# A change to a kernel

A Trainium2 kernel in Tile. Each change is traced through the code before it is run; then its result is given, and at the end why.

## The inputs

From the reference program:

~~~python
D_MODEL = 1024
BATCH = 1
SEQ = 512
DEPTH = 2
N_MIXERS = 2
N_ATTN_LAYERS = (DEPTH + 1) // 2
N_MLSTM_LAYERS = DEPTH // 2
DIL_CONFIGS = ((128, 1), (512, 4), (2048, 16))
N_GROUPS = len(DIL_CONFIGS)
ATTN_HEADS = 8
ATTN_HEAD_DIM = 128
ATTN_WIDTH = ATTN_HEADS * ATTN_HEAD_DIM
ATTN_IN_WIDTH = N_GROUPS * 3 * ATTN_WIDTH
ROT_DIM = ATTN_HEAD_DIM // 4
ROPE_THETA = 500000.0
BLOCK = 128
MLSTM_HEADS = 8
MLSTM_QK_DIM = D_MODEL // 2 // MLSTM_HEADS
MLSTM_V_DIM = D_MODEL // MLSTM_HEADS
QK_WIDTH = MLSTM_HEADS * MLSTM_QK_DIM
MLSTM_IN_WIDTH = 2 * QK_WIDTH + 2 * D_MODEL + 2 * MLSTM_HEADS
MLSTM_CHUNK = 64
CONV_WIDTH = 4
D_FF = -(-8 * D_MODEL // (3 * 256)) * 256
RMS_EPS = 1e-6
kernel_name = 'hybrid_dilated_attn_mlstm'
_drawn_inputs = setup_inputs
def setup_inputs(seed: int = 0) -> dict:
    key = jax.random.key(seed)
    ks = jax.random.split(key, 20)
    def dense(k, shape, fan_in):
        return jax.random.normal(k, shape, jnp.float32) * (fan_in ** -0.5)
    def gain(k, shape):
        return 1.0 + 0.05 * jax.random.normal(k, shape, jnp.float32)
    x = jax.random.normal(ks[0], (BATCH, SEQ, D_MODEL), jnp.float32)
    offset = jax.random.randint(ks[1], (BATCH, 1), 0, 4096, dtype=jnp.int32)
    positions = offset + jnp.arange(SEQ, dtype=jnp.int32)[None, :]
    return {
        'x': x,
        'positions': positions,
        'attn_norm': gain(ks[2], (N_ATTN_LAYERS, D_MODEL)),
        'attn_w_in': dense(ks[3], (N_ATTN_LAYERS, D_MODEL, ATTN_IN_WIDTH), D_MODEL),
        'attn_w_out': dense(ks[4], (N_ATTN_LAYERS, ATTN_WIDTH, D_MODEL), ATTN_WIDTH),
        'mlstm_norm': gain(ks[5], (N_MLSTM_LAYERS, D_MODEL)),
        'mlstm_w_in': dense(ks[6], (N_MLSTM_LAYERS, D_MODEL, MLSTM_IN_WIDTH), D_MODEL),
        'mlstm_conv_w': dense(ks[7], (N_MLSTM_LAYERS, CONV_WIDTH, 2 * QK_WIDTH), CONV_WIDTH),
        'mlstm_conv_b': 0.02 * jax.random.normal(ks[8], (N_MLSTM_LAYERS, 2 * QK_WIDTH), jnp.float32),
        'mlstm_ig_bias': 0.1 * jax.random.normal(ks[9], (N_MLSTM_LAYERS, MLSTM_HEADS), jnp.float32),
        'mlstm_fg_bias': 3.0 + 0.1 * jax.random.normal(ks[10], (N_MLSTM_LAYERS, MLSTM_HEADS), jnp.float32),
        'mlstm_head_gain': gain(ks[11], (N_MLSTM_LAYERS, D_MODEL)),
        'mlstm_w_out': dense(ks[12], (N_MLSTM_LAYERS, D_MODEL, D_MODEL), D_MODEL),
        'ffn_norm': gain(ks[13], (DEPTH, D_MODEL)),
        'ffn_w_in': dense(ks[14], (DEPTH, D_MODEL, 2 * D_FF), D_MODEL),
        'ffn_w_out': dense(ks[15], (DEPTH, D_FF, D_MODEL), D_FF),
        'final_norm': gain(ks[16], (D_MODEL,)),
    }
def setup_inputs(seed=0):
    import zlib
    import numpy as np
    out = dict(_drawn_inputs(seed))
    spreads = {}
    factors = {'attn_norm': 2.711,
     'mlstm_conv_b': 4.767,
     'mlstm_ig_bias': 200.0,
     'mlstm_fg_bias': 32.08,
     'mlstm_head_gain': 5.13}
    for name, (base, spread) in spreads.items():
        noise = np.random.default_rng([zlib.crc32(name.encode()), seed]).standard_normal(out[name].shape)
        drawn = base * np.exp(spread * noise) if base else spread * noise
        out[name] = jnp.asarray(drawn.astype(out[name].dtype))
    for name, factor in factors.items():
        out[name] = (out[name] * factor).astype(out[name].dtype)
    return out
~~~

## The kernel

This version passes the check below. Parts that the changes do not touch are left out, as marked.

~~~python
import itertools
import math
from contextlib import ExitStack, nullcontext
import numpy as np
import concourse.bass as bass
import concourse.tile as tile
from concourse import mybir
from concourse._compat import with_exitstack
F32 = mybir.dt.float32
F32R = mybir.dt.float32r
I32 = mybir.dt.int32
AF = mybir.ActivationFunctionType
ALU = mybir.AluOpType
AX = mybir.AxisListType
P = 128
SEQ = 512
D = 1024
KC = D // P
TB = SEQ // P
HEADS = 8
D_FF = 2816
FC = D_FF // P
EPS = 1e-6
NEG = -1e30
QK_SCALE = 128.0 ** -0.5
TWO_PI = 2.0 * math.pi
ROUND = 1.5 * 2.0 ** 23
# ... lines 28 to 30 left out
RUN_AT = (2, 3, 5, 10)
LAST_AT = (2, 4)
STACK_AT = (9, 11, 14, 16)
HEAD_AT = ((9, 11, 13), (10, 13, 15), (12, 15, 17), (13, 16, 18), (15, 18, 19), (16, 19, 21), (18, 21, 22), (19, 21, 23))
W_BUFS = 3
SPLITS = [(0, 0), (0, 1), (1, 0)]
K_ID, K_MB, K_INV, K_SGN, K_MT, K_MA, K_M1, K_M2, K_G, K_END = (
    0, 128, 132, 133, 134, 262, 518, 646, 774, 902)
def shape_constants():
# ... lines 40 to 52 left out
    c[:, K_INV] = np.tile(inv, 8)
# ... lines 54 to 60 left out
):
# ... lines 62 to 64 left out
    def pool(stack, name, **kw):
        return stack.enter_context(tc.tile_pool(name=name, bufs=1, **kw))
    cp = pool(ctx, "const")
    xp = pool(ctx, "act")
    wp = pool(ctx, "w")
    ps = pool(ctx, "psum", space=bass.MemoryType.PSUM)
    cst = cp.tile([P, K_MA], F32, name="cst")
    ident = cst[:, K_ID:K_ID + P]
    mask_causal_t = cst[:, K_MT:K_MT + P]
    nc.sync.dma_start(cst[:, :K_MT], consts[:, :K_MT])
    attn_rows = cp.tile([KC, P], F32, name="attn_rows")
    nc.gpsimd.dma_start(attn_rows, attn_norm.rearrange("a (r p) -> (a r) p", p=P))
    ones = cp.tile([P, 1], F32, name="ones")
    nc.vector.memset(ones, 1.0)
    ones_r = cp.tile([P, P], F32R, name="ones_r")
    nc.vector.tensor_copy(ones_r, ones.to_broadcast([P, P]))
    idle_w = xp.tile([P, SEQ], F32R, tag="xl%d" % (KC - 1), name="idle_w")
    nc.vector.tensor_copy(idle_w, ones.to_broadcast([P, SEQ]))
    idle_ps = ps.tile([P, 512], F32, tag="t", name="idle", bufs=1)
    def idle(n):
        for i in range(n):
            nc.tensor.matmul(idle_ps, ones_r, idle_w, start=True, stop=True)
    idle(10)
    cols = cp.tile([P, 80], F32, name="cols")
    rows = cp.tile([80 - KC, P], F32, name="rows")
    row_of = {"attn": 0}
    def load_rows():
        r0 = KC
        for key, src in (
            ("mlstm", mlstm_norm[0:1]), ("ffn", ffn_norm), ("head", mlstm_head_gain[0:1]),
            ("convb", mlstm_conv_b[0:1]), ("convw", mlstm_conv_w[0]),
        ):
            flat = src.rearrange("a (r p) -> (a r) p", p=P)
            n = flat.shape[0]
            row_of[key] = r0
            nc.gpsimd.dma_start(rows[r0 - KC:r0 - KC + n, :], flat)
            r0 += n
    def transpose_rows():
        tp = ps.tile([P, 512], F32, tag="t", name="rowsT", bufs=1)
        nc.tensor.transpose(tp[:, :80 - KC], rows, ident[:80 - KC, :80 - KC])
        nc.vector.tensor_copy(cols[:, KC:], tp[:, :80 - KC])
    def col(key, i):
        return cols[:, row_of[key] + i:row_of[key] + i + 1]
# ... lines 108 to 110 left out
    def defer(n, fn):
        later.append((tick[0] + n, next(order), fn))
    def advance():
        tick[0] += 1
        run_deferred(lambda t: t <= tick[0])
    def run_deferred(due=lambda t: True):
        while True:
            ready = sorted((e for e in later if due(e[0])), key=lambda e: e[:2])
            if not ready:
                return
            later.remove(ready[0])
            ready[0][2]()
    fence = [None]
    def last_on(engine):
        for ins in reversed(nc.cur_bb.bb.instructions):
            if ins.engine == engine:
                return ins
    def last_on_pe():
        return last_on(mybir.EngineType.PE)
    def run(*fns):
        n0 = len(nc.cur_bb.bb.instructions)
        with tc.issue_after(last_on_pe()):
            for fn in fns:
                fn()
        end = last_on_pe()
        for ins in nc.cur_bb.bb.instructions[n0:]:
            if ins.engine == end.engine and ins is not end:
                tc.add_manual_dep(end, ins.name, mybir.DependencyInfo(
                    mybir.DependencyClass.NoSync, mybir.DependencyReason.DATA), reason="run")
        fence[0] = end
    def fenced():
        return tc.issue_after(fence[0]) if fence[0] is not None else nullcontext()
    def acc_tile(name):
        return ps.tile([P, 512], F32, tag="acc", name=name, bufs=3)
    def rsqrt_newton(tp_pool, v, n, name, y=None):
        if y is None:
            y = tp_pool.tile([P, n], F32, tag="rs_y%d" % n, name=name + "_y", bufs=2)
        a = tp_pool.tile([P, n], F32, tag="rs_a%d" % n, name=name + "_a", bufs=2)
        nc.vector.tensor_single_scalar(a.bitcast(I32), v.bitcast(I32), 1, op=ALU.arith_shift_right)
        nc.vector.tensor_scalar(y.bitcast(I32), a.bitcast(I32), -1, 0x5F3759DF, op0=ALU.mult, op1=ALU.add)
        for _ in range(3):
            nc.vector.scalar_tensor_tensor(a, y, -0.5, y, op0=ALU.mult, op1=ALU.mult)
            nc.vector.tensor_tensor(a, a, v, op=ALU.mult)
            nc.vector.scalar_tensor_tensor(y, a, 1.5, y, op0=ALU.add, op1=ALU.mult)
        return y
    def load_chunk(src, shape, name):
        n = int(np.prod(shape[1:]))
        view = lambda t: t[:, :n].rearrange("p (a b) -> p a b", a=shape[1])
        raw = wp.tile([P, 1024], F32, tag="wraw", name=name + "_w", bufs=W_BUFS)
        nc.sync.dma_start(view(raw), src)
        return raw, n, view, name
    def split_chunk(chunk):
        raw, n, view, name = chunk
        hi = wp.tile([P, 1024], F32R, tag="whi", name=name + "_h", bufs=W_BUFS)
        lo = wp.tile([P, 1024], F32R, tag="wlo", name=name + "_l", bufs=W_BUFS)
        nc.scalar.activation(hi[:, :n], raw[:, :n], AF.Copy)
        nc.vector.tensor_tensor(lo[:, :n], raw[:, :n], hi[:, :n].bitcast(F32), op=ALU.subtract)
        return view(hi), view(lo)
    def split_weights(src, shape, name):
        return split_chunk(load_chunk(src, shape, name))
    def weight_chunk(w2d, ch, c0, n, name):
        src = w2d[ch * 4 * P:(ch * 4 + n) * P, c0:c0 + 256].rearrange("(k p) n -> p k n", p=P)
        return load_chunk(src, [P, n, 256], name)
    def split_act(hi, lo, src, gain):
        if gain is None:
            nc.scalar.activation(hi, src, AF.Copy)
            nc.vector.tensor_tensor(lo, src, hi.bitcast(F32), op=ALU.subtract)
        else:
            nc.scalar.activation(hi, src, AF.Copy, scale=gain)
            nc.vector.scalar_tensor_tensor(lo, src, gain, hi.bitcast(F32), op0=ALU.mult, op1=ALU.subtract)
    def x_tiles(name):
        hi = [xp.tile([P, SEQ], F32R, tag="xh%d" % k, name="%s_h%d" % (name, k)) for k in range(KC)]
        lo = [xp.tile([P, SEQ], F32R, tag="xl%d" % k, name="%s_l%d" % (name, k)) for k in range(KC)]
        return hi, lo
    def multiply(acc, whl, pairs, ch, m, nk, ks=None):
        for k in ks or range(min(4, nk - 4 * ch)):
            kk = 4 * ch + k
            for a, b in SPLITS:
                nc.tensor.matmul(
                    acc, whl[a][:, k, m * P:(m + 1) * P], pairs[b][kk],
                    start=(kk == 0 and (a, b) == SPLITS[0]),
                    stop=(kk == nk - 1 and (a, b) == SPLITS[-1]))
    def project(pairs, w2d, c0, nk, evac, name, hook=None, ready=()):
        acc = [acc_tile("%s_%d" % (name, m)) for m in range(2)]
        for ch in range((nk + 3) // 4):
            n = min(4, nk - 4 * ch)
            whl = ready.pop(0) if ready else split_chunk(weight_chunk(w2d, ch, c0, n, "%s_k%d" % (name, ch)))
            for m in range(2):
                with fenced():
                    multiply(acc[m], whl, pairs, ch, m, nk)
                if 4 * ch + n == nk and hook is None:
                    evac(m, acc[m])
            if 4 * ch + n == nk and hook is not None:
                hook()
                for m in range(2):
                    evac(m, acc[m])
            advance()
    def project_tokens(pairs, w2d, c0, evac, name, tok=lambda t, tb: t[:, tb * P:(tb + 1) * P]):
        acc = [acc_tile("%s_%d" % (name, m)) for m in range(2)]
        for ch in range(KC // 4):
            whl = split_chunk(weight_chunk(w2d, ch, c0, 4, "%s_k%d" % (name, ch)))
            for m in range(2):
                with fenced():
                    for i, k in itertools.product(range(2), range(4)):
                        kk = ch * 4 + k
                        for a, b in SPLITS:
                            nc.tensor.matmul(
                                acc[m][:, i * 256:(i + 1) * 256],
                                tok(pairs[a][kk], 2 * m + i), whl[b][:, k, :],
                                start=(kk == 0 and i == 0 and (a, b) == SPLITS[0]),
                                stop=(kk == KC - 1 and (a, b) == SPLITS[-1]),
                                skip_group_check=True)
                if ch == KC // 4 - 1:
                    evac(m, acc[m])
            advance()
    def transpose_into(dst_ps, i, src, n=P):
        nc.tensor.transpose(dst_ps[:, i * n:(i + 1) * n], src, ident)
    def inverse_rms(v, name, box=None, then=None):
        r = npl.tile([P, TB], F32, tag="rtok", name=name + "r", bufs=2)
        rbc = npl.tile([P, SEQ], F32, tag="rbc", name=name + "rbc")
        parts = {}
        def finish():
            nc.vector.tensor_scalar(v, v, 1.0 / D, EPS, op0=ALU.mult, op1=ALU.add)
            rsqrt_newton(npl, v, TB, name + "r", r)
            rhl = npl.tile([P, 2, TB], F32R, tag="rhl", name=name + "rhl", bufs=2)
            nc.vector.tensor_copy(rhl[:, 0], r)
            nc.vector.tensor_tensor(rhl[:, 1], r, rhl[:, 0].bitcast(F32), op=ALU.subtract)
            for part in range(2):
                dg = parts[part] = npl.tile([P, SEQ], F32R, tag=("ssum", "sq")[part], name=name + "dg",
                                               bufs=1 + part)
                for tb in range(TB):
                    nc.vector.tensor_scalar(dg[:, tb * P:(tb + 1) * P], ident,
                                            rhl[:, part, tb:tb + 1].bitcast(F32), None, op0=ALU.mult)
        def hook():
            bp = ps.tile([P, 512], F32, tag="t", name=name + "bc", bufs=1)
            for part in range(2):
                nc.tensor.matmul(bp, ones_r, parts[part], start=(part == 0), stop=(part == 1))
            nc.vector.tensor_copy(rbc, bp)
            if then is not None:
                then(bp)
# ... lines 251 to 258 left out
    h = [hp.tile([P, SEQ], F32, tag="h", name="h%d" % k, bufs=KC + 1) for k in range(KC)]
    with ExitStack() as actx:
        ap = pool(actx, "attn")
        dp = pool(actx, "scratch", space=bass.MemoryType.DRAM)
        R = 32
        mask_part = cst[:, K_MB:K_MB + 4]
        acst = ap.tile([P, K_END - K_MA], F32, name="acst")
        part = lambda at, w: acst[:, at - K_MA:at - K_MA + w]
        mask_band, mask_causal, mask_dil, perm = part(K_MA, 2 * P), part(K_M1, P), part(K_M2, P), part(K_G, P)
        cosn, sinn = (ap.tile([R, SEQ], F32, tag="pt", name=nm, bufs=2) for nm in ("cosn", "sinn"))
        sinr = ap.tile([R, SEQ], F32, name="sinr")
        posi = ap.tile([P, SEQ], I32, tag="rt", name="posi", bufs=2)
        nc.scalar.dma_start(posi.rearrange("(c r) s -> c r s", c=4)[:, 0], positions[0:1].to_broadcast([4, SEQ]))
        warm = cp.tile([P, 1], F32, name="warm")
        nc.scalar.activation(warm, ones[:, 0:1], AF.Sin)
        tmp = ap.tile([P, 2, SEQ], F32, tag="vf", name="angles")
        ang, n, sn, cs = (tmp[:, 0, i * P:(i + 1) * P] for i in range(4))
        def rope_turns():
            nc.vector.memset(n, 0.0)
            for c in range(4):
                s = slice(32 * c, 32 * c + 1)
                nc.vector.tensor_copy(n[s], posi[s].rearrange("p (j c) -> p c j", c=4)[:, c])
            nc.vector.stream_shuffle(ang, n, [0] * 32)
            nc.vector.tensor_scalar(ang, ang, cst[:, K_INV:K_INV + 1], None, op0=ALU.mult)
            nc.vector.tensor_scalar(n, ang, 1.0 / TWO_PI, ROUND, op0=ALU.mult, op1=ALU.add)
        def rope_angles():
            nc.vector.tensor_scalar(n, n, ROUND, None, op0=ALU.subtract)
            for c in (C1, C2, C3):
                nc.vector.scalar_tensor_tensor(ang, n, -c, ang, op0=ALU.mult, op1=ALU.add)
            nc.vector.tensor_scalar(ang, ang, math.pi, -math.pi, op0=ALU.min, op1=ALU.max)
        def rope_tables():
            nc.scalar.activation(sn, ang, AF.Sin)
            nc.scalar.activation(cs, ang, AF.Sin, scale=0.5)
            nc.vector.tensor_scalar(sn, sn, cst[:, K_SGN:K_SGN + 1], None, op0=ALU.mult)
            nc.vector.scalar_tensor_tensor(cs, cs, -2.0, cs, op0=ALU.mult, op1=ALU.mult)
            nc.vector.tensor_scalar(cs, cs, 1.0, None, op0=ALU.add)
            for c in range(4):
                s = slice(32 * c, 32 * c + 32)
                nc.gpsimd.tensor_copy(sinn[:, c * P:(c + 1) * P], sn[s])
                nc.gpsimd.tensor_copy(cosn[:, c * P:(c + 1) * P], cs[s])
        def tok_tile(name):
            return ap.tile([P, 2, SEQ], F32, tag="qk", name=name, bufs=6)
        xtok = ap.tile([P, TB, D], F32, tag="heads", name="x_tok")
        raws = [wp.tile([P, 1024], F32, tag="wraw", name="first%d_w" % i, bufs=W_BUFS) for i in range(2)]
# ... lines 303 to 311 left out
        pair = x_tiles("xa")
        banks = [("s", 2), ("s", 2), ("acc", 3), ("acc", 3), ("acc", 3), ("t", 1), ("s", 2), ("s", 2)]
        xps = {}
        def behind(fn, *args, engine=mybir.EngineType.PE):
            with tc.issue_after(last_on(engine)):
                fn(*args)
        def x_in(k):
            tag, bufs = banks[k]
            tp = xps[k] = ps.tile([P, 512], F32, tag=tag, name="xT%d" % k, bufs=bufs)
            for tb in range(TB):
                transpose_into(tp, tb, xtok[:, tb, k * P:(k + 1) * P])
            split_act(pair[0][k], pair[1][k], tp, col("attn", k))
        def gains():
            tp = ps.tile([P, 512], F32, tag="acc", name="arT", bufs=3)
            nc.tensor.transpose(tp[:, :KC], attn_rows, ident[:KC, :KC])
            nc.vector.tensor_copy(cols[:, :KC], tp[:, :KC])
        def x_keep(k):
            if k < 4:
                nc.vector.tensor_copy(h[k], xps[k])
            else:
                nc.scalar.activation(h[k], xps[k], AF.Copy)
        his = [wp.tile([P, 1024], F32R, tag="whi", name="first%d_h" % i, bufs=W_BUFS) for i in range(2)]
        los = [wp.tile([P, 1024], F32R, tag="wlo", name="first%d_l" % i, bufs=W_BUFS) for i in range(2)]
        facc = [ps.tile([P, 512], F32, tag="o", name="a0g0q_%d" % m, bufs=2) for m in range(2)]
        def first_split(q):
            hi, lo = piece(his, q), piece(los, q)
            nc.scalar.activation(hi, piece(raws, q), AF.Copy)
            nc.vector.tensor_tensor(lo, piece(raws, q), hi.bitcast(F32), op=ALU.subtract)
        def first_mm(q):
            hi, lo = piece(his, q), piece(los, q)
            for m in range(2):
                for k in range(2):
                    kk = 2 * q + k
                    for a, b in SPLITS:
                        w = (hi, lo)[a][:, k * 256 + m * P:k * 256 + (m + 1) * P]
                        nc.tensor.matmul(facc[m], w, pair[b][kk],
                                         start=(kk == 0 and (a, b) == SPLITS[0]),
                                         stop=(kk == KC - 1 and (a, b) == SPLITS[-1]))
        ready = []
        ss2 = ap.tile([P, 2, TB], F32, name="x_ss")
        def squares(hf):
            for tb in range(TB):
                sq = ap.tile([P, 512], F32, tag="v", name="x_sq", bufs=3)
                nc.scalar.activation(sq, xtok[:, tb, hf * 512:(hf + 1) * 512], AF.Square,
                                     accum_out=ss2[:, hf, tb:tb + 1])
        ACT, DVE = mybir.EngineType.Activation, mybir.EngineType.DVE
        def both(fn, *args):
            with tc.issue_after(last_on(ACT)):
                behind(fn, *args, engine=DVE)
        def x_quarter(q):
            for k in (2 * q, 2 * q + 1):
                behind(x_in, k)
# ... lines 364 to 385 left out
        for ch in range(2):
            both(lambda: ready.append(split_chunk(weight_chunk(w_in, ch, D, 4, "a0g0k_k%d" % ch))))
        behind(squares, 1, engine=ACT)
        v = npl.tile([P, TB], F32, tag="rs_v4", name="xv", bufs=2)
# ... lines 390 to 392 left out
        rbc, rtok, bc_hook = inverse_rms(v, "x", box, then=lambda bp: rope_scale(bp))
# ... lines 394 to 397 left out
        rnat = ap.tile([P, TB], F32, name="rnat")
        def natural_rstd():
            ex = ap.tile([P, TB, 4], F32, name="rnat_ex")
            nc.vector.tensor_tensor(ex, rtok.unsqueeze(2).to_broadcast([P, TB, 4]),
                                    mask_part.unsqueeze(1).to_broadcast([P, TB, 4]), op=ALU.mult)
            tp = ps.tile([P, 512], F32, tag="t", name="rnat_ps", bufs=1)
            nc.tensor.matmul(tp[:, :16], perm, ex.rearrange("p b c -> p (b c)"), start=True, stop=True)
            ex2 = ap.tile([P, 4, TB], F32, name="rnat_ex2")
            nc.vector.tensor_tensor(ex2, tp[:, :16].rearrange("p (b c) -> p c b", b=TB),
                                    mask_part.unsqueeze(1).to_broadcast([P, 4, TB]), op=ALU.mult)
            nc.vector.tensor_reduce(rnat, ex2, axis=AX.X, op=ALU.add)
        defer(4, natural_rstd)
        defer(5, transpose_rows)
        def by_block(t):
            return t.rearrange("p (c b j) -> p b c j", c=4, b=TB)
        def in_order(t):
            return t.rearrange("p (b c j) -> p b c j", c=4, b=TB)
        def rope_scale(bp):
            nc.vector.tensor_tensor(sinr, bp[:R], sinn, op=ALU.mult)
            nc.vector.tensor_tensor(rbc[:R], bp[:R], cosn, op=ALU.mult)
        shift = [(k + 16) % 32 for k in range(32)]
        def rope_part(sh, m, acc):
            nc.vector.stream_shuffle(sh[:, m, :], acc[:R], shift)
        def rotate(t, sh, blocks):
            nc.vector.tensor_tensor(sh, sh, sinr.unsqueeze(1).to_broadcast([R, 2, SEQ]), op=ALU.mult)
            if blocks:
                for i in range(2):
                    nc.vector.tensor_tensor(in_order(t[:R, i]), in_order(t[:R, i]), by_block(sh[:, i]), op=ALU.add)
            else:
                nc.vector.tensor_tensor(t[:R], t[:R], sh, op=ALU.add)
        o_all = []
        def o_head(k):
            if not o_all:
                o_all.append(ap.tile([P, HEADS, SEQ], F32, tag="heads", name="oT"))
            return o_all[0][:, k]
        def attention_pair(pr):
            nm = "a%d" % pr
            mx = ap.tile([P, 2, 2, 4], F32, tag="mx", name=nm + "mx", bufs=2)
            nb = ap.tile([P, 2, 2, 4], F32, tag="nb", name=nm + "nb", bufs=2)
            dn = ap.tile([P, 2, 2, 4], F32, tag="dn", name=nm + "dn", bufs=2)
            own = ap.tile([P, 2, 2, 2, 4], F32, tag="own", name=nm + "own", bufs=2)
            oth = ap.tile([P, 2, 2, 2, 4], F32, tag="oth", name=nm + "oth", bufs=2)
            p = [ap.tile([P, 15, P], F32, tag="p", name="%sp%d" % (nm, i), bufs=3) for i in range(2)]
            p0, p12 = [t[:, :7] for t in p], [t[:, 7:] for t in p]
            pts, vt, weight = {}, [], []
            def score_bank(i, name):
                return ps.tile([P, 512], F32, tag="so"[i], name=name, bufs=2)
# ... lines 445 to 494 left out
            def exchange():
                ex = ap.tile([P, 2, 2, 2, 4, 4], F32, tag="ex", name=nm + "ex")
# ... lines 497 to 501 left out
                xps = ps.tile([P, 512], F32, tag="t", name=nm + "xps", bufs=1)
                nc.tensor.matmul(xps[:, :P], perm, ex.rearrange("p s o i b c -> p (s o i b c)"), start=True, stop=True)
                ex2 = ap.tile([P, 8, 4, 4], F32, tag="ex2", name=nm + "ex2")
# ... lines 505 to 510 left out
            def joint():
                exchange()
                cf = ap.tile([P, 16], F32, tag="cf", name=nm + "cf", bufs=2)
                ee = ap.tile([P, 2, 16], F32, tag="ee", name=nm + "ee", bufs=2)
# ... lines 515 to 526 left out
            def weigh(i):
                cf4 = weight[0]
                for b in range(4):
                    pb = max(2 * b - 1, 0)
                    blk = p0[i][:, pb:2 * b + 1, :].rearrange("p a b -> p (a b)")
                    nc.vector.tensor_scalar(blk, blk, cf4[:, 0, i, b:b + 1], None, op0=ALU.mult)
                for c in range(4):
                    blk = p12[i].rearrange("p (g c) k -> p c g k", g=2)[:, c]
                    nc.vector.tensor_scalar(blk, blk, cf4[:, 1, i, c:c + 1], None, op0=ALU.mult)
            def turn():
                for i in range(2):
                    tp = ps.tile([P, 512], F32, tag="s", name=nm + "vT", bufs=2)
                    for b in range(TB):
                        transpose_into(tp, b, vf0[:, i, b * P:(b + 1) * P])
                    for b in range(TB):
                        nc.scalar.activation(v0[:, b, i * P:(i + 1) * P], tp[:, b * P:(b + 1) * P], AF.Copy,
                                             scale=rnat[:, b:b + 1])
            def transposes(i):
                t = ap.tile([P, 4, 15, R], F32, tag="p", name=nm + "pB", bufs=3)
                nc.vector.transpose(t.rearrange("p b n i -> p n b i"), p[i])
                d = pts[i] = dp.tile([4, R, 4, 15 * R], F32, tag="d", name=nm + "pD", bufs=2)
                for a in range(4):
                    nc.gpsimd.dma_start(d.rearrange("b j a x -> a j b x")[a],
                                        t[R * a:R * (a + 1)].rearrange("p b n i -> p b (n i)"))
            def bring(i):
                pt = ap.tile([P, 4, 15, R], F32, tag="pt", name=nm + "pT", bufs=2)
                nc.gpsimd.dma_start(pt.rearrange("p a n i -> p (a n i)"), pts[i].rearrange("b j a x -> (b j) (a x)"))
                pts[i] = pt
            def values(i, out=None):
                pt = pts[i]
                hs = slice(i * P, (i + 1) * P)
                op = ps.tile([P, 512], F32, tag="o", name=nm + "o", bufs=2)
# ... lines 559 to 574 left out
            for g in range(3):
# ... lines 576 to 578 left out
                for part in range(2):
                    t = tok_tile("%sg%d_%s" % (nm, g, "qk"[part]))
                    sh = ap.tile([R, 2, SEQ], F32, tag="rt", name="rot", bufs=2)
                    def evac(m, acc, t=t, sh=sh, g=g):
                        if g == 0:
                            nc.vector.tensor_tensor(in_order(t[:, m]), by_block(acc), by_block(rbc), op=ALU.mult)
                        else:
                            nc.vector.tensor_tensor(t[:, m], acc, rbc, op=ALU.mult)
                        rope_part(sh, m, acc)
                    start = pr == 0 and g == 0 and part == 0
                    if start:
                        def first_evac(evac=evac):
                            bc_hook()
                            for m in range(2):
                                evac(m, facc[m])
# ... lines 594 to 613 left out
            for g in range(3):
                v = ap.tile([P, TB, 256], F32, tag="v", name="%sv%d" % (nm, g), bufs=3)
                vt.append(v)
                def evac_v(m, acc, v=v):
                    for i in range(2):
                        tb = 2 * m + i
                        nc.scalar.activation(v[:, tb, :], acc[:, i * 256:(i + 1) * 256], AF.Copy,
                                             scale=rtok[:, tb:tb + 1])
                if g == 0:
                    vf0, v0 = ap.tile([P, 2, SEQ], F32, tag="vf", name=nm + "vf"), v
                    def evac_f(m, acc, vf=vf0):
                        nc.scalar.activation(in_order(vf[:, m]), by_block(acc), AF.Copy)
# ... lines 626 to 631 left out
        pair = x_tiles("ao")
        for k in range(HEADS - 2):
            split_act(pair[0][k], pair[1][k], o_head(k), None)
        def add_to_h(c):
            def evac(m, acc):
                nc.vector.tensor_tensor(h[2 * c + m], acc, h[2 * c + m], op=ALU.add)
            return evac
        def out_project(pairs, w2d, nk, name, first=0, end=KC // 2):
            for c in range(first, end):
                project(pairs, w2d, c * 256, nk, add_to_h(c), "%s%d" % (name, c))
        assert not later
        acc = [[acc_tile("awo0_%d" % m) for m in range(2)],
               [ps.tile([P, 512], F32, tag="s", name="awo1_%d" % m, bufs=2) for m in range(2)]]
        def out_part(c, whl, ch, ks=None, last=False):
            for m in range(2):
                with fenced():
                    multiply(acc[c][m], whl, pair, ch, m, KC, ks)
                if last:
                    add_to_h(c)(m, acc[c][m])
        def out_weights(c, ch):
            return split_chunk(weight_chunk(attn_w_out[0], ch, c * 256, 4, "awo%d_k%d" % (c, ch)))
# ... lines 653 to 655 left out
        whl = [out_weights(c, 1) for c in range(2)]
# ... lines 657 to 663 left out
    def norm(key, k0, name):
        pair = x_tiles(name)
        ssum = npl.tile([P, SEQ], F32, tag="ssum", name=name + "ssum")
        for k in range(KC):
# ... lines 668 to 670 left out
            else:
                sq = npl.tile([P, SEQ], F32, tag="sq", name=name + "sq", bufs=2)
                nc.scalar.activation(sq, h[k], AF.Square)
                nc.vector.tensor_tensor(ssum, ssum, sq, op=ALU.add)
        v = npl.tile([P, TB], F32, tag="rs_v4", name=name + "v", bufs=2)
        box = {}
        def sums():
            sp = ps.tile([P, 512], F32, tag="t", name=name + "ss", bufs=1)
            for tb in range(TB):
                nc.tensor.matmul(sp[:, tb:tb + 1], ssum[:, tb * P:(tb + 1) * P], ones[:, 0:1],
                                 start=True, stop=True)
            nc.vector.tensor_copy(v, sp[:, :TB])
            box["finish"]()
# ... lines 684 to 686 left out
    def ffn_in(layer, fp, pair, rbc, hook):
        wi = ffn_w_in[layer]
        ah = [fp.tile([P, SEQ], F32R, name="f%dah%d" % (layer, j)) for j in range(FC)]
        al = [fp.tile([P, SEQ], F32R, name="f%dal%d" % (layer, j)) for j in range(FC)]
        banks = itertools.cycle(("acc", "acc", "acc", "s", "s", "o", "o"))
        for j in range(0, FC, 2):
            nm = "f%dj%d" % (layer, j)
            acc = {}
            for half in range(2):
                for m in range(2):
                    tag = next(banks)
                    acc[half, m] = ps.tile([P, 512], F32, tag=tag, name="%s_%d%d" % (nm, half, m),
                                           bufs=3 if tag == "acc" else 2)
            gates = {}
            for ch in range(KC // 4):
                for half in range(2):
# ... lines 703 to 705 left out
                    if ch == KC // 4 - 1:
                        if j == 0 and half == 0:
                            hook()
                        for m in range(2):
                            t = fp.tile([P, SEQ], F32, tag="gu%d" % half, name=nm + "gu", bufs=3 - half)
# ... lines 711 to 719 left out
    pair, rbc, _, hook = norm("ffn", 0, "n1")
    with ExitStack() as fctx:
# ... lines 722 to 724 left out
        def natural(c):
            def evac(m, acc):
                t = hp.tile([P, SEQ], F32, tag="h", name="hn%d" % (2 * c + m), bufs=KC + 1)
                nc.vector.tensor_tensor(t.rearrange("p (j c) -> p c j", c=4),
                                        acc.rearrange("p (c j) -> p c j", c=4),
                                        old[2 * c + m].rearrange("p (c j) -> p c j", c=4), op=ALU.add)
                h.append(t)
            return evac
        for c in range(KC // 2):
            project(a, ffn_w_out[0], c * 256, FC, natural(c), "fo%d" % c)
    pair, rbc, rtok, hook = norm("mlstm", 0, "n2")
    w_in2 = mlstm_w_in[0]
    with ExitStack() as mctx:
        mp = pool(mctx, "mlstm")
        H = HEADS
        blk = lambda t: t.rearrange("p (b s) -> p b s", b=TB)
        FB = 32 * (TB - 1) + H
        def y_tile(k, name):
            return mp.tile([P, SEQ], F32, tag="my%d" % k, name=name)
        qk = [mp.tile([P, SEQ], F32, name="mqk%d" % k) for k in range(KC)]
        pre = [mp.tile([P, SEQ + 3], F32, name="pre%d" % i) for i in range(2)]
        for t in pre:
            nc.gpsimd.memset(t[:, 0:3], 0.0)
        def project_qk(c, hook=None):
            def evac(m, acc):
                nc.vector.tensor_tensor(pre[m][:, 3:], acc, rbc, op=ALU.mult)
            project(pair, w_in2, c * 256, KC, evac, "mqk%d" % c, hook=hook)
        def convolve(c):
            for m in range(2):
                j = 2 * c + m
                u = mp.tile([P, SEQ], F32, tag="conv", name="conv%d" % j, bufs=2)
                nc.vector.tensor_scalar(u, pre[m][:, 0:SEQ], col("convw", j), None, op0=ALU.mult)
                for w in range(1, 4):
                    nc.vector.scalar_tensor_tensor(u, pre[m][:, w:w + SEQ], col("convw", w * KC + j), u,
                                                   op0=ALU.mult, op1=ALU.add)
                nc.scalar.activation(qk[j], u, AF.Silu, bias=col("convb", j))
        vaug = mp.tile([P, TB, H, P + 1], F32, name="vaug")
        for tb in range(TB):
            nc.gpsimd.memset(vaug[:, tb, :, P:P + 1], 1.0)
        def project_v(pr):
            def evac(m, acc):
                for i in range(2):
                    tb = 2 * m + i
                    nc.scalar.activation(
                        vaug[:, tb, 2 * pr:2 * pr + 2, 0:P],
                        acc[:, i * 256:(i + 1) * 256].rearrange("p (h d) -> p h d", h=2),
                        AF.Copy, scale=rtok[:, tb:tb + 1])
            project_tokens(pair, w_in2, D + pr * 256, evac, "mv%d" % pr)
        graw = mp.tile([P, KC, 2 * H], F32, name="graw")
        nc.scalar.dma_start(graw, w_in2[:, 3 * D:3 * D + 2 * H].rearrange("(k p) n -> p k n", p=P))
        bias2 = mp.tile([H, 2], F32, name="gbias")
        nc.scalar.dma_start(bias2[:, 0:1], mlstm_ig_bias.rearrange("o h -> h o"))
        nc.scalar.dma_start(bias2[:, 1:2], mlstm_fg_bias.rearrange("o h -> h o"))
        sel = mp.tile([P, H, P], F32R, name="sel")
# ... lines 779 to 783 left out
        def gates():
            gh = wp.tile([P, KC, P], F32R, tag="whi", name="gates_h", bufs=W_BUFS)
            nc.gpsimd.memset(gh.bitcast(F32), 0.0)
            for o in range(2):
                s = slice(32 * o, 32 * o + H)
                w = graw[:, :, o * H:(o + 1) * H]
                nc.scalar.activation(gh[:, :, s], w, AF.Copy)
                nc.vector.tensor_tensor(gh[:, :, 64 + 32 * o:64 + 32 * o + H], w, gh[:, :, s].bitcast(F32),
                                        op=ALU.subtract)
            for k in range(KC):
                for b_ in range(2):
                    nc.tensor.matmul(gacc, gh[:, k, :], pair[b_][k], start=(k == 0 and b_ == 0),
                                     stop=(k == KC - 1 and b_ == 1))
        fblk = mp.tile([FB, P], F32, name="fblk")
        eblk = mp.tile([FB, P], F32, name="eblk")
        zblk = mp.tile([FB, P], F32, name="zblk")
        z2blk = mp.tile([FB, P], F32, name="z2blk")
# ... lines 801 to 805 left out
        mneg = mp.tile([P, SEQ], F32R, name="mneg")
        nc.gpsimd.memset(mneg.bitcast(F32), 0.0)
        base = tick[0]
        project_v(0)
        gates()
        hook()
        ve = nc.vector
# ... lines 813 to 841 left out
        ve.tensor_tensor(emn, mt, bl, op=ALU.add)
        nc.scalar.activation(emn, emn, AF.Exp, scale=-1.0)
        npair = TB * (TB + 1) // 2
        brow = [mp.tile([P, TB - kb, P], F32, tag="e%d" % kb, name="brow%d" % kb, bufs=2)[:H] for kb in range(TB)]
        bcol = mp.tile([P, npair + TB, H], F32, name="bcol")
        pidx = {}
        i = 0
        for kb in range(TB):
            for qb in range(kb, TB):
                pidx[kb, qb] = i
                to = brow[kb][:, qb - kb]
                if qb == kb:
                    ve.tensor_copy(to, ig[:, kb * P:(kb + 1) * P])
                else:
                    ve.tensor_scalar(to, brow[kb][:, qb - kb - 1], bl[:, qb * P - 1:qb * P], None, op0=ALU.add)
                i += 1
        def exponents():
            tp = ps.tile([P, 512], F32, tag="t", name="bT", bufs=1)
            for (kb, qb), i in pidx.items():
                nc.tensor.transpose(tp[:, i * H:(i + 1) * H], brow[kb][:, qb - kb], ident[:H, :H])
            for b in range(TB):
                i = npair + b
                nc.tensor.transpose(tp[:, i * H:(i + 1) * H], emn[:, b * P:(b + 1) * P], ident[:H, :H])
            nc.vector.tensor_copy(bcol.rearrange("p a b -> p (a b)"), tp[:, :(npair + TB) * H])
        project_v(1)
        stacks = {}
        def stack(p):
            for i in range(2):
                own, oth = slice(i * 64, i * 64 + 64), slice(64 - i * 64, 128 - i * 64)
                q, k = qk[p][own], qk[4 + p][own]
                ks = mp.tile([P, SEQ], F32R, tag="ks%d" % i, name="ks%d_%d" % (p, i), bufs=2)
                qs = mp.tile([P, SEQ], F32R, tag="qs%d" % i, name="qs%d_%d" % (p, i), bufs=2)
                nc.scalar.activation(ks[own], k, AF.Copy)
                nc.vector.tensor_tensor(ks[oth], k, ks[own].bitcast(F32), op=ALU.subtract)
                nc.scalar.activation(qs[own], q, AF.Copy)
                nc.scalar.activation(qs[oth], q, AF.Copy)
                ql = mp.tile([P, SEQ], F32R, tag="ql%d" % i, name="ql%d_%d" % (p, i), bufs=2)
                nc.vector.tensor_tensor(ql[own], q, qs[own].bitcast(F32), op=ALU.subtract)
                nc.gpsimd.tensor_copy(ql[oth], ql[own].bitcast(F32))
                stacks[2 * p + i] = (ks, qs, ql)
        y = [None] * H
        sms, nums, yts = {}, {}, {}
        def weights(hh):
            nm = "m%d" % hh
            ks, qs, ql = stacks[hh]
            nb = ps.tile([P, 512], F32, tag="t", name=nm + "nb", bufs=1)
            nc.tensor.matmul(nb, sel[:, hh, :], mneg, start=True, stop=True)
            tmp = mp.tile([P, TB, P], F32, tag="dtmp", name=nm + "d", bufs=2)
            nc.vector.tensor_tensor(tmp, blk(nb), mask_causal_t.unsqueeze(1).to_broadcast([P, TB, P]), op=ALU.add)
            sm = []
            for kb in range(TB):
                w = SEQ - kb * P
                e = mp.tile([P, w], F32, tag="e%d" % kb, name=nm + "e", bufs=2)
                bias = lambda qb: bcol[:, pidx[kb, qb], hh:hh + 1]
                nc.scalar.activation(e[:, :P], tmp[:, kb, :], AF.Exp, bias=bias(kb))
                for qb in range(kb + 1, TB):
                    o = (qb - kb) * P
                    nc.scalar.activation(e[:, o:o + P], nb[:, qb * P:(qb + 1) * P], AF.Exp, bias=bias(qb))
                sp = ps.tile([P, 512], F32, tag="s", name=nm + "s", bufs=2)
                nc.tensor.matmul(sp[:, :w], ks[:, kb * P:(kb + 1) * P], qs[:, kb * P:], start=True, stop=False)
                nc.tensor.matmul(sp[:, :w], ks[:, kb * P:(kb + 1) * P], ql[:, kb * P:], start=False, stop=True)
                nc.vector.scalar_tensor_tensor(e, sp[:, :w], 0.125, e, op0=ALU.mult, op1=ALU.mult)
                sm.append(e)
            sms[hh] = sm
        def numerators(hh):
            nm = "m%d" % hh
            sm = sms[hh]
            num = [ps.tile([P, 512], F32, tag="o", name=nm + "num", bufs=2) for _ in range(2)]
            nv = lambda qb: num[qb // 2][:, (qb % 2) * 256:(qb % 2) * 256 + P + 1]
            for qb in range(TB):
                for kb in range(qb + 1):
                    o = (qb - kb) * P
                    nc.tensor.matmul(nv(qb), sm[kb][:, o:o + P], vaug[:, kb, hh, :],
                                     start=(kb == 0), stop=(kb == qb))
            rr = mp.tile([P, TB], F32, tag="rr", name=nm + "rr", bufs=2)
            aa = mp.tile([P, TB], F32, tag="aa", name=nm + "aa", bufs=2)
            s2 = mp.tile([P, TB], F32, tag="s2", name=nm + "s2", bufs=2)
            for t in range(2):
                den = num[t].rearrange("p (a b) -> p a b", a=2)[:, :, P]
                nc.vector.tensor_copy(rr[:, 2 * t:2 * t + 2], den)
            nc.vector.scalar_tensor_tensor(aa, rr, -1.0, rr, op0=ALU.mult, op1=ALU.max)
            nc.vector.tensor_tensor(aa, aa, bcol[:, npair:, hh], op=ALU.max)
            nc.vector.reciprocal(rr, aa)
            for qb in range(TB):
                junk = mp.tile([P, P], F32, tag="junk", name=nm + "j", bufs=2)
                nc.scalar.activation(junk, nv(qb)[:, :P], AF.Square, scale=rr[:, qb:qb + 1],
                                     accum_out=s2[:, qb:qb + 1])
            nc.vector.tensor_scalar(s2, s2, 1.0 / P, EPS, op0=ALU.mult, op1=ALU.add)
            rq = rsqrt_newton(mp, s2, TB, nm + "rq")
            nc.vector.tensor_tensor(rr, rr, rq, op=ALU.mult)
            yt = mp.tile([P, SEQ], F32, tag="yt", name=nm + "yt", bufs=2)
            for qb in range(TB):
                nc.vector.tensor_scalar(yt[:, qb * P:(qb + 1) * P], nv(qb)[:, :P], rr[:, qb:qb + 1], None,
                                        op0=ALU.mult)
            yts[hh] = yt
        def outputs(hh):
            tp = ps.tile([P, 512], F32, tag="t", name="m%dyT" % hh, bufs=1)
            for qb in range(TB):
                transpose_into(tp, qb, yts[hh][:, qb * P:(qb + 1) * P])
            y[hh] = y_tile(hh, "y%d" % hh)
            nc.scalar.activation(y[hh], tp, AF.Copy)
        def at_tick(t, fn):
            defer(base + t - tick[0], fn)
        at_tick(8, exponents)
        for p, t in enumerate(STACK_AT):
            at_tick(t, lambda p=p: stack(p))
        for hh, (t0_, t1_, t2_) in enumerate(HEAD_AT):
            at_tick(t0_, lambda hh=hh: weights(hh))
            at_tick(t1_, lambda hh=hh: numerators(hh))
            at_tick(t2_, lambda hh=hh: outputs(hh))
        for c in (0, 2, 1, 3):
            project_qk(c)
            convolve(c)
        project_v(2)
        project_v(3)
        ypair = x_tiles("yo")
        hg = mp.tile([P, H], F32, name="halfgain")
        nc.vector.tensor_scalar(hg, cols[:, row_of["head"]:row_of["head"] + H], 0.5, None, op0=ALU.mult)
        for c in range(KC // 2):
            def evac(m, acc, c=c):
                j = 2 * c + m
                t = mp.tile([P, SEQ], F32, tag="conv", name="og%d" % j, bufs=2)
                nc.vector.tensor_tensor(t, acc, rbc, op=ALU.mult)
                nc.scalar.activation(t, t, AF.Tanh, scale=0.5)
                nc.vector.scalar_tensor_tensor(y[j], t, 1.0, y[j], op0=ALU.add, op1=ALU.mult)
            project(pair, w_in2, 2 * D + c * 256, KC, evac, "mo%d" % c)
        run_deferred()
        for j in range(H):
            split_act(ypair[0][j], ypair[1][j], y[j], hg[:, j:j + 1])
    out_project(ypair, mlstm_w_out[0], KC, "mwo")
    pair, rbc, _, hook = norm("ffn", KC, "n3")
    with ExitStack() as fctx:
        fp = pool(fctx, "ffn1")
        gbc = fp.tile([P, D], F32, name="gbc")
        nc.gpsimd.dma_start(gbc, final_norm.unsqueeze(0).to_broadcast([P, D]))
        a = ffn_in(1, fp, pair, rbc, hook)
        ht = [[None, None] for _ in range(TB)]
        def residual(i):
            tb, n = i // 2, i % 2
            tp = ps.tile([P, 512], F32, tag="so"[i % 2], name="hT%d" % i, bufs=2)
            for k in range(4):
                transpose_into(tp, k, h[4 * n + k][:, tb * P:(tb + 1) * P])
            t = xp.tile([P, SEQ], F32, tag="xh%d" % i, name="ht%d" % i)
            nc.scalar.activation(t, tp, AF.Copy)
            ht[tb][n] = t
        wo = ffn_w_out[1]
        NCH = FC // 2
        fss = fp.tile([P, TB, 3], F32, name="fss")
        fpre, fv, fr, fa = (fp.tile([P, TB], F32, name="f" + n) for n in ("pre", "v", "r", "a"))
# ... lines 991 to 993 left out
        for n in range(2):
            acc = ([acc_tile("fin%d" % i) for i in range(3)] + [ps.tile([P, 512], F32, tag="t", name="fin3", bufs=1)]
                   if n == 0 else
                   [ps.tile([P, 512], F32, tag=tg, name="fin4", bufs=2) for tg in ("s", "s", "o", "o")]
                   + [acc_tile("fin5")])
            tiles = [(tb, tb, slice(0, 512)) for tb in range(TB)]
            if n == 1:
                tiles[-1:] = [(TB - 1, TB - 1, slice(0, 256)), (TB, TB - 1, slice(256, 512))]
            def mm(whl, ch, i, tb, cs):
                for k in range(2):
                    kk = 2 * ch + k
                    for a_, b_ in SPLITS:
                        nc.tensor.matmul(acc[i][:, cs], a[a_][kk][:, tb * P:(tb + 1) * P], whl[b_][:, k, cs],
                                         start=(kk == 0 and (a_, b_) == SPLITS[0]),
                                         stop=(kk == FC - 1 and (a_, b_) == SPLITS[-1]))
            def load(ch):
                src = wo[ch * 2 * P:(ch + 1) * 2 * P, n * 512:(n + 1) * 512].rearrange("(k p) n -> p k n", p=P)
                return split_weights(src, [P, 2, 512], "fw%d_%d" % (n, ch))
# ... lines 1012 to 1019 left out
            for at, tb, cs in tiles:
# ... lines 1021 to 1024 left out
                junk = npl.tile([P, SEQ], F32, tag="sq", name="fsq", bufs=2)
# ... lines 1026 to 1047 left out
_INS = ['x', 'positions', 'attn_norm', 'attn_w_in', 'attn_w_out', 'mlstm_norm', 'mlstm_w_in',
        'mlstm_conv_w', 'mlstm_conv_b', 'mlstm_ig_bias', 'mlstm_fg_bias', 'mlstm_head_gain',
        'mlstm_w_out', 'ffn_norm', 'ffn_w_in', 'ffn_w_out', 'final_norm']
def kernel(**inputs):
# ... lines 1052 to 1057 left out
    for name, a in feed:
        arrays[f"in_{name}_dram"] = a
        args.append(nc.dram_tensor(f"in_{name}_dram", a.shape, mybir.dt.from_np(a.dtype), kind="ExternalInput").ap())
    args.append(nc.dram_tensor("out_0_dram", (1, SEQ, D), F32, kind="ExternalOutput").ap())
# ... lines 1062 to 1066 left out
~~~

## The check

Each version is built for the chip and then run in the instruction-level simulator with its race detector on. The run must end, and the outputs must be finite and agree with the reference within bounds. A version can fail by a data race, a semaphore race, a deadlock, NaN or inf, wrong values, a read of memory that it has not written, or a refusal by the build. The simulator fills memory that was never written with NaN and refuses most reads of bytes that still belong to an earlier tile. Tile gives a tile its slot at its first write; tiles of one tag take their slots in the order in which the code first writes them, while other ready work may be reordered; a deadlock over slots is found when the kernel is built. The race detector takes semaphore waits and drains, with what follows from them, as order. Queue order serves between TensorE's matmuls and transposes, except in the row-tile case below; on another engine it does not order a compute instruction's write after an earlier compute instruction's read, whatever the distance. It also counts as data races, when nothing orders them, two engines on one PSUM bank and 32-partition quadrant, reads included; two matmuls from different row tiles of one tiling mode into one bank and quadrant; and two Pool instructions in which different Q7 cores both read or both write the same 16 partitions, the cores being counted from each operand's start partition. A wait on an engine's compute instruction covers its earlier compute instructions. Most reads of SBUF or PSUM bytes last written under another tensor's name are refused, padding included.

## Change 1, to the kernel above

~~~diff
--- before.py
+++ after.py
@@ -31,7 +31,7 @@
 RUN_AT = (2, 3, 5, 10)
 LAST_AT = (2, 4)
 STACK_AT = (9, 11, 14, 16)
-HEAD_AT = ((9, 11, 13), (10, 13, 15), (12, 15, 17), (13, 16, 18), (15, 18, 19), (16, 19, 21), (18, 21, 22), (19, 21, 23))
+WEIGHTS_AT = (10, 11, 12, 13, 15, 16, 18, 19)
 W_BUFS = 3
 SPLITS = [(0, 0), (0, 1), (1, 0)]
 K_ID, K_MB, K_INV, K_SGN, K_MT, K_MA, K_M1, K_M2, K_G, K_END = (
@@ -222,6 +222,25 @@
                                 skip_group_check=True)
                 if ch == KC // 4 - 1:
                     evac(m, acc[m])
+            advance()
+    def project_tokens_wide(pairs, parts, accs, evac, name, chunks=range(KC // 2)):
+        w = 512 // len(parts)
+        for ch in chunks:
+            raw = wp.tile([P, 1024], F32, tag="wraw", name="%s_k%d_w" % (name, ch), bufs=W_BUFS)
+            for i, part in enumerate(parts):
+                nc.sync.dma_start(raw.rearrange("p (k g n) -> p k g n", k=2, n=w)[:, :, i],
+                                  part[2 * ch * P:2 * (ch + 1) * P].rearrange("(k p) n -> p k n", p=P))
+            whl = split_chunk((raw, 1024, lambda t: t.rearrange("p (k n) -> p k n", k=2), "%s_k%d" % (name, ch)))
+            for tb in range(TB):
+                with fenced():
+                    for k in range(2):
+                        kk = 2 * ch + k
+                        for a, b in SPLITS:
+                            nc.tensor.matmul(accs[tb], pairs[a][kk][:, tb * P:(tb + 1) * P], whl[b][:, k, :],
+                                             start=(kk == 0 and (a, b) == SPLITS[0]),
+                                             stop=(kk == KC - 1 and (a, b) == SPLITS[-1]))
+                if ch == KC // 2 - 1:
+                    evac(tb, accs[tb])
             advance()
     def transpose_into(dst_ps, i, src, n=P):
         nc.tensor.transpose(dst_ps[:, i * n:(i + 1) * n], src, ident)
@@ -806,7 +825,13 @@
         mneg = mp.tile([P, SEQ], F32R, name="mneg")
         nc.gpsimd.memset(mneg.bitcast(F32), 0.0)
         base = tick[0]
-        project_v(0)
+        wide = [ps.tile([P, 512], F32, tag=tag, name="mv0", bufs=2) for tag in "soso"]
+        def evac_wide(tb, acc):
+            nc.scalar.activation(vaug[:, tb, 0:4, 0:P], acc.rearrange("p (h d) -> p h d", h=4), AF.Copy,
+                                 scale=rtok[:, tb:tb + 1])
+        def first_values(chunks):
+            project_tokens_wide(pair, [w_in2[:, D:D + 512]], wide, evac_wide, "mv0", chunks)
+        first_values((0, 1))
         gates()
         hook()
         ve = nc.vector
@@ -863,7 +888,7 @@
                 i = npair + b
                 nc.tensor.transpose(tp[:, i * H:(i + 1) * H], emn[:, b * P:(b + 1) * P], ident[:H, :H])
             nc.vector.tensor_copy(bcol.rearrange("p a b -> p (a b)"), tp[:, :(npair + TB) * H])
-        project_v(1)
+        first_values((2, 3))
         stacks = {}
         def stack(p):
             for i in range(2):
@@ -906,7 +931,7 @@
         def numerators(hh):
             nm = "m%d" % hh
             sm = sms[hh]
-            num = [ps.tile([P, 512], F32, tag="o", name=nm + "num", bufs=2) for _ in range(2)]
+            num = [ps.tile([P, 512], F32, tag="os"[hh == H - 1], name=nm + "num", bufs=2) for _ in range(2)]
             nv = lambda qb: num[qb // 2][:, (qb % 2) * 256:(qb % 2) * 256 + P + 1]
             for qb in range(TB):
                 for kb in range(qb + 1):
@@ -935,7 +960,7 @@
                                         op0=ALU.mult)
             yts[hh] = yt
         def outputs(hh):
-            tp = ps.tile([P, 512], F32, tag="t", name="m%dyT" % hh, bufs=1)
+            tp = ps.tile([P, 512], F32, tag="to"[hh == H - 1], name="m%dyT" % hh, bufs=1 + (hh == H - 1))
             for qb in range(TB):
                 transpose_into(tp, qb, yts[hh][:, qb * P:(qb + 1) * P])
             y[hh] = y_tile(hh, "y%d" % hh)
@@ -945,10 +970,13 @@
         at_tick(8, exponents)
         for p, t in enumerate(STACK_AT):
             at_tick(t, lambda p=p: stack(p))
-        for hh, (t0_, t1_, t2_) in enumerate(HEAD_AT):
-            at_tick(t0_, lambda hh=hh: weights(hh))
-            at_tick(t1_, lambda hh=hh: numerators(hh))
-            at_tick(t2_, lambda hh=hh: outputs(hh))
+        for hh, t in enumerate(WEIGHTS_AT):
+            at_tick(t, lambda hh=hh: weights(hh))
+        num, out_ = (lambda hh: lambda: numerators(hh)), (lambda hh: lambda: outputs(hh))
+        for t, fns in ((12, [num(0)]), (13, [num(1)]), (15, [out_(0), num(2)]), (16, [out_(1), num(3)]),
+                       (18, [out_(2), num(4)]), (19, [out_(3), num(5)]), (20, [num(6)]),
+                       (21, [out_(4), num(7), out_(5)]), (23, [out_(6), out_(7)])):
+            at_tick(t, lambda fns=fns: run(*fns))
         for c in (0, 2, 1, 3):
             project_qk(c)
             convolve(c)
~~~

### Trace

1. The hunks, in order.
- `HEAD_AT` gives way to `WEIGHTS_AT`; only `weights(0)` (9 to 10) and `weights(1)` (10 to 11) move.
- New `project_tokens_wide`: a [P,1024] "wraw" tile per chunk, "whi"/"wlo" through `split_chunk`, four 512-wide accumulators.
- `project_v(0)` becomes `first_values((0, 1))`; `wide` takes PSUM tags s, o, s, o with `bufs=2`; `evac_wide` writes `vaug[:, tb, 0:4, 0:P]`.
- `project_v(1)` becomes `first_values((2, 3))`.
- `numerators(7)` uses tag "s" instead of "o".
- `outputs(7)` uses tag "o", `bufs=2`, instead of "t".
- `numerators` and `outputs` are rescheduled and wrapped in `run`.

2. Does the wide load address the right weights? One part, so `w` = 512. For ch = 0 the source is rows 0:256 of `w_in2[:, 1024:1536]` as [128, 2, 512]; the destination `[:, :, 0]` of `p k g n` is [128, 2, 512], all 1024 columns, so `split_chunk` reads only written bytes. ch = 3 reads rows 768:1024, kk = 6, 7. Columns 1024:1536 are those of `project_v(0)` and `project_v(1)`, heads 0 to 3, matching `h=4`.

3. Are the matmuls legal and grouped? Stationary `pairs[a][kk][:, tb*P:(tb+1)*P]` is [128,128], moving `whl[b][:, k, :]` is [128,512], output 512 fp32, the one-bank limit that the Trainium skill's "PSUM — Partial Sum Buffer" states. `start` falls on kk = 0 in the first call, `stop` on kk = 7 in the second; each bank holds one group. `evac` fires at `ch == 3`, after that `stop`. `evac_wide` reads `rtok`, as the old `project_v(0)` evacuation did; it now comes after `hook()`, later than before.

4. Can the slots be had? Tags t, acc, s, o hold 1 + 3 + 2 + 2 = 8 banks. `wide` keeps both "s" and both "o" slots open from ch = 0 to ch = 3, across `gates()`, `hook()` and lines 813 to 841. The printed hook allocates `tag="t"`. `gates()` writes `gacc`, whose allocation is in lines 779 to 783 or 801 to 805, left out; the printed lines do not show the tag. `gh` takes one of three "whi" slots; chunks 0 and 1 free theirs once their matmuls have read them, without needing `gh`.

5. Ticks relative to `base`. Each `first_values` call advances twice: ticks 2 and 4, as before. `project_qk(0)`: 5, 6; `(2)`: 7, 8; `(1)`: 9, 10; `(3)`: 11, 12. `project_v(2)`: 13, 14; `project_v(3)`: 15, 16. The "mo" projections: 17-18, 19-20, 21-22, 23-24, with `evac` traced before the second advance of each.

6. Order within a tick is registration order: `exponents`, `stack`, `weights`, then the `run` lists. `stack(0)` at 9 follows `convolve(0)` and `convolve(2)` (qk 0, 1, 4, 5). `stack(1)` at 11 precedes `weights(2)` at 12; `stack(2)` at 14 precedes `weights(4)` at 15; `stack(3)` at 16 precedes `weights(6)` at 18. The "ks" tags have `bufs=2`: `stack(2)` needs the slots of `stack(0)`, last read by `weights(0)` and `weights(1)` at 10 and 11. Closed.

7. Do the "e" tags (`bufs=2`) free in time? `brow` is read by `exponents` at 8. The sequence is W0 (10), W1 (11), W2 then N0 (12), W3 then N1 (13), W4, O0, N2 (15), W5, O1, N3 (16), W6, O2, N4 (18), W7, O3, N5 (19), N6 (20). At tick 12, `weights(2)` writes a third tile of tag "e0" while `sms[0]` and `sms[1]` are unread; the slot frees only when `numerators(0)` has read `sm[0]`, and that is traced afterwards.

8. Was that order present in the passing code? The old loop registered by head, so at tick 13 it ran N0, N1, then W3, but W2 sat at 12, before N0 at 11? No: old N0 was at 11, ahead of W2 at 12, and N1 at 13 ahead of W3 at 13. Every `weights(h+2)` followed `numerators(h)` in trace order. The change reverses this at ticks 12, 13, 15, 16, 18, 19. Reversal alone is survivable, since other ready work may be reordered; the question is whether `run` ties N0 behind a blocked instruction.

9. `run` opens `with tc.issue_after(last_on_pe())`, adding an edge from every TensorE instruction of the block to the last TensorE instruction traced. At tick 12 that is the last matmul of `weights(2)`: `nc.tensor.matmul(sp[:, :w], ks[...], ql[...], start=False, stop=True)` for kb = 3. So all N0 matmuls come after it.

10. What does that matmul need? `sp` has tag "s", two slots. kb = 0 takes one slot and kb = 1 the other. kb = 2 needs the kb = 0 or the kb = 1 slot released; for kb = 0 that needs its reader `nc.vector.scalar_tensor_tensor(e, sp[:, :w], 0.125, e, ...)`. That instruction reads and writes `e` of tag "e0" for head 2, first written by `nc.scalar.activation(e[:, :P], tmp[:, kb, :], AF.Exp, ...)`, which needs an "e0" slot. Both are held by heads 0 and 1. kb = 3 likewise needs kb = 0 or kb = 1 released; "e1" has two slots, also held by heads 0 and 1.

11. Who frees them? `nc.tensor.matmul(nv(qb), sm[kb][:, o:o + P], vaug[:, kb, hh, :], ...)` in N0 (or N1, itself behind `weights(3)` and so later still). The chain: N0 matmul after W2's kb = 3 matmul; that matmul after an "s" slot; the slot after the VectorE multiply of kb = 0 or 1; the multiply after an "e0" or "e1" slot; the slot after the N0 matmuls. No third slot exists under `bufs=2`, and no reordering breaks the `issue_after` edge. The cycle is closed on every schedule.

12. Remaining places, briefly. "yt" (`bufs=2`): each list puts O(h) ahead of N(h+2), and at 21 O4 precedes N7; N6 at 20 writes `yt` while yt4 and yt5 are live, and its slot frees at O4, whose transposes follow the last TensorE instruction, not N6's VectorE tail. `y[0]`, `y[1]` exist by 16, before the first "mo" evacuation; `y[2]`, `y[3]` by 19; `y[4]`, `y[5]` at 21; `y[6]`, `y[7]` at 23. `vaug` heads 4, 5 are written before tick 14 and heads 6, 7 before 16, ahead of N4 at 18. Tags "s" for N7 and "o" for O7 both carry `bufs=2`, agreeing with other uses.

13. Weighing. The wide projection is sound in shapes, flags and data; the `gacc` tag is unseen. The cycle of steps 9 to 11 rests on printed lines, holds on every schedule, and concerns slots, so it should be found when the kernel is built, before any instruction is simulated. The forecast is a deadlock.

Verdict before the run: it deadlocks (chance of passing: 7 in 100).

### Result

The version deadlocked.

~~~text
DeadlockException: Deadlock detected!
Tile m3nb_7560 (needed by I-7561, InstMatmult from kernel.py::913) is waiting for a slot of tag 't' of pool 'psum' (bufs=1); all of that tag's slots are held by m2nb_7410.
Tile m2s_7434 (needed by I-7435, InstMatmult from kernel.py::926) is waiting for a slot of tag 's' of pool 'psum' (bufs=2); all of that tag's slots are held by m2s_7419, m2s_7427.
Tile m2e_7414 (needed by I-7415, InstActivation from kernel.py::921) is waiting for a slot of tag 'e0' of pool 'mlstm' (bufs=2); all of that tag's slots are held by m0e_7252, m1e_7348.
Tile m2e_7423 (needed by I-7424, InstActivation from kernel.py::921) is waiting for a slot of tag 'e1' of pool 'mlstm' (bufs=2); all of that tag's slots are held by m0e_7261, m1e_7357.
Tile m2e_7431 (needed by I-7432, InstActivation from kernel.py::921) is waiting for a slot of tag 'e2' of pool 'mlstm' (bufs=2); all of that tag's slots are held by m0e_7269, m1e_7365.
Tile m2e_7438 (needed by I-7439, InstActivation from kernel.py::921) is waiting for a slot of tag 'e3' of pool 'mlstm' (bufs=2); all of that tag's slots are held by m0e_7276, m1e_7372.
Tile mv3_k1_h_7865 (needed by I-7867, InstActivation from kernel.py::166) is waiting for a slot of tag 'whi' of pool 'w' (bufs=3); all of that tag's slots are held by mv2_k0_h_7508, mv2_k1_h_7644, mv3_k0_h_7722.
Tile qs3_0_7922 (needed by I-7925, InstActivation from kernel.py::901) is waiting for a slot of tag 'qs0' of pool 'mlstm' (bufs=2); all of that tag's slots are held by qs1_0_7327, qs2_0_7701.
Tile qs3_1_7931 (needed by I-7934, InstActivation from kernel.py::901) is waiting for a slot of tag 'qs1' of pool 'mlstm' (bufs=2); all of that tag's slots are held by qs1_1_7336, qs2_1_7710.
Tile ks3_0_7921 (needed by I-7923, InstActivation from kernel.py::899) is waiting for a slot of tag 'ks0' of pool 'mlstm' (bufs=2); all of that tag's slots are held by ks1_0_7326, ks2_0_7700.
[cut]
~~~

## Trying a fix

Steps 8 to 11 found it: `m2e_7414` waits on 'e0' behind `m0e_7252` and `m1e_7348`, `m2s_7434` behind `m2s_7419` and `m2s_7427`. The message is cut. `run(num(h))` must be registered before `weights(h+2)`; all six shared ticks need it, so the loops swap.

~~~diff
--- before.py
+++ after.py
@@ -971,6 +971,4 @@
         for p, t in enumerate(STACK_AT):
             at_tick(t, lambda p=p: stack(p))
-        for hh, t in enumerate(WEIGHTS_AT):
-            at_tick(t, lambda hh=hh: weights(hh))
         num, out_ = (lambda hh: lambda: numerators(hh)), (lambda hh: lambda: outputs(hh))
         for t, fns in ((12, [num(0)]), (13, [num(1)]), (15, [out_(0), num(2)]), (16, [out_(1), num(3)]),
@@ -978,4 +976,6 @@
                        (21, [out_(4), num(7), out_(5)]), (23, [out_(6), out_(7)])):
             at_tick(t, lambda fns=fns: run(*fns))
+        for hh, t in enumerate(WEIGHTS_AT):
+            at_tick(t, lambda hh=hh: weights(hh))
         for c in (0, 2, 1, 3):
             project_qk(c)
~~~

Each `run` is now tied to a matmul traced before `weights(h+2)`, so `numerators(h)` can free its "e" slots first. No slot count changes. `yt6` waits for `outputs(4)` and `yt7` for `outputs(5)`, neither of whose transposes needs the waiting VectorE tail. The risks are a fault in the cut message or a later one in the tail with tags "s" and "o"; both look smaller than the chance of passing. Chance of passing: 85 in 100.

The patched version passed the check.

The run confirms that swapping the two loops removes the deadlock, which the build had found; the patched version then passed in the simulator and was not run on a chip. It cures the fault and keeps every hunk of the change, with tag "yt" still at two slots. It gives up only the tracing of `weights` before the same tick's `run` list. "Each `run`" is too wide: the lists at 20, 21 and 23 share no tick with `weights`.

## Why change 1 failed

The rule comes from the code and the message: a third tile under `bufs=2` waits for the last reader of one of the two earlier tiles, and the last readers of both must not be placed, by `issue_after` or by what follows from it, behind an instruction that depends on the third tile. Before, `numerators` was not wrapped in `run`, so no `issue_after` edge tied it behind `weights`, and `HEAD_AT` also kept the trace order: `numerators(0)` at 11 preceded `weights(2)` at 12, and entries of equal tick ran in head order.

On a chip. The build stops while the instructions are being ordered, so no program exists and nothing reaches a chip.

The trace in hindsight. Steps 9 to 11 decided it: the `issue_after` edge from `numerators(0)` to the last matmul of `weights(2)`, through tags "s" and "e0"/"e1".

Step 8 is false in "at tick 13 it ran N0, N1, then W3": old tick 13 ran `outputs(0)`, `numerators(1)`, `weights(3)`, and N0 ran at 11, as the step then corrects.

Step 4 left the tag of `gacc` open, because it stands in left-out lines. The message places the stall at head 2, past `gates()`, and the patched version keeps `wide` and passes, so that doubt is closed.

Step 12 is false in "each list puts O(h) ahead of N(h+2)": the list at tick 21 traces `numerators(7)` before `outputs(5)`. That order is harmless, as the patched version passes with two "yt" slots: the transposes of `outputs(5)` need nothing from the waiting tail of `numerators(7)`.

To carry over. When deferred stages are re-registered or wrapped in `issue_after`, list the trace order within and across ticks. Check that, of the tiles that hold a tag's slots, at least one has no reader ordered behind an instruction that depends on the tile waiting for a slot of that tag.
